# A change to a kernel

A Trainium2 kernel in raw Bass. Each change is traced through the code before it is run; then its result is given, and at the end why.

## The inputs

From the reference program:

~~~python
D_MODEL = 1024
BATCH = 1
SEQ = 1024
DEPTH = 1
DEC_BATCH = 8
DEC_SEQ = 16
PAST_LEN = 512
CHUNK = 64
SB_HEADS = 8
SB_HEAD_DIM = 64
SB_WIDTH = SB_HEADS * SB_HEAD_DIM
SB_Q_BLOCK = 128
HG_HEADS = 4
HG_KEY_DIM = 128
HG_VAL_DIM = 128
HG_KEY_WIDTH = HG_HEADS * HG_KEY_DIM
HG_VAL_WIDTH = HG_HEADS * HG_VAL_DIM
HG_BLOCK = 16
NORM_EPS = 1e-6
IN_SIZES = (SB_WIDTH, SB_WIDTH, SB_WIDTH, SB_WIDTH,
            HG_KEY_WIDTH, HG_KEY_WIDTH, HG_VAL_WIDTH, HG_VAL_WIDTH,
            D_MODEL, D_MODEL)
IN_WIDTH = sum(IN_SIZES)
kernel_name = 'stickbreak_hgrn2_streaming_step'
_drawn_inputs = setup_inputs
def setup_inputs(seed: int = 0) -> dict:
    key = jax.random.key(seed)
    ks = jax.random.split(key, 16)
    f32 = jnp.float32
    nrm = lambda k, shape: jax.random.normal(k, shape, f32)
    return {
        'x_prompt': nrm(ks[0], (BATCH, SEQ, D_MODEL)),
        'x_sample': nrm(ks[1], (DEC_BATCH, DEC_SEQ, D_MODEL)),
        'cache_sb_k': nrm(ks[2], (DEPTH, DEC_BATCH, PAST_LEN, SB_HEADS, SB_HEAD_DIM)),
        'cache_sb_v': nrm(ks[3], (DEPTH, DEC_BATCH, PAST_LEN, SB_HEADS, SB_HEAD_DIM)),
        'state_hgrn': 0.5 * nrm(ks[4], (DEPTH, DEC_BATCH, HG_HEADS, HG_KEY_DIM, HG_VAL_DIM)),
        'g_pre': 1.0 + 0.02 * nrm(ks[5], (DEPTH, D_MODEL)),
        'w_in': nrm(ks[6], (DEPTH, D_MODEL, IN_WIDTH)) * D_MODEL ** -0.5,
        'b_gate': 0.02 * nrm(ks[7], (DEPTH, 2 * D_MODEL)),
        'hg_lb_raw': 0.1 * nrm(ks[8], (DEPTH + 1, HG_KEY_WIDTH)),
        'hg_norm_g': 1.0 + 0.02 * nrm(ks[9], (DEPTH, HG_HEADS, HG_VAL_DIM)),
        'w_branch_a': nrm(ks[10], (DEPTH, SB_WIDTH, D_MODEL)) * SB_WIDTH ** -0.5,
        'w_branch_b': nrm(ks[11], (DEPTH, HG_VAL_WIDTH, D_MODEL)) * HG_VAL_WIDTH ** -0.5,
        'w_out': nrm(ks[12], (DEPTH, D_MODEL, D_MODEL)) * D_MODEL ** -0.5,
        'g_post': 1.0 + 0.02 * nrm(ks[13], (DEPTH, D_MODEL)),
    }
def setup_inputs(seed=0):
    import zlib
    import numpy as np
    out = dict(_drawn_inputs(seed))
    spreads = {}
    factors = {}
    for name, (base, spread) in spreads.items():
        noise = np.random.default_rng([zlib.crc32(name.encode()), seed]).standard_normal(out[name].shape)
        drawn = base * np.exp(spread * noise) if base else spread * noise
        out[name] = jnp.asarray(drawn.astype(out[name].dtype))
    for name, factor in factors.items():
        out[name] = (out[name] * factor).astype(out[name].dtype)
    return out
~~~

## The kernel

This version passes the check below. Parts that the changes do not touch are left out, as marked.

~~~python
from contextlib import ExitStack
import numpy as np
import concourse.bass as bass
from concourse import mybir
F32 = mybir.dt.float32
F32R = mybir.dt.float32r
ALU = mybir.AluOpType
ACT = mybir.ActivationFunctionType
P = 128
D = 1024
SEQ, STREAMS, DSEQ, PAST = 1024, 8, 16, 512
TOK = SEQ + STREAMS * DSEQ
WIN = 384
NW = TOK // WIN
KT_N = D // P
PAIRS = 4
DH = 64
QW = 512
# ... lines 19 to 21 left out
BIG = 3.0e38
# ... lines 23 to 28 stand in the diff
C1 = {"ident": (0, 128), "bgate": (128, 16), "lbraw": (144, 8), "hgn": (152, 4), "gpre": (156, 8), "gpost": (164, 8),
# ... lines 30 to 36 left out
STEPS = attention_steps()
assert len(STEPS) == NS
def diagonal(n):
    wd, j, _ = STEPS[n]
    return j >= 4 * wd
def first_col(n):
    wd, j, _ = STEPS[n]
# ... lines 44 to 64 left out
MERGE = [("gate", dm, kind) for dm in range(3) for kind in range(2)] + [("branch", dm, 0) for dm in range(3)]
# ... lines 66 to 74 left out
    what, dm, kind = MERGE[g - GATE_G0]
    assert what == "gate"
    return gate_window_no(dm, kind, 0)
GATE_B_SLOT = (8, 7, 6, 8, 7, 8, 7, 8)
def slot_user_before(dm, kind):
    slot = dm if kind == 0 else GATE_B_SLOT[dm]
    return max([d for d in range(dm) if GATE_B_SLOT[d] == slot], default=-1)
ROW_OF = (4, 5, 6, 3, 0, 1, 2, 7)
# ... lines 83 to 90 left out
    wd, j, _ = STEPS[n]
# ... lines 92 to 97 left out
SW = PAST + P
GROUPS = ((0, 4), (4, 8), (8, 9))
OUT_STEP = (5, 9, 10)
MS_STEP = (6, 10, 11)
STACK_STEPS = (9, 10, 11)
RELOAD_STEPS = (7, 9, 11)
def build(nc, xT, wch, ckT, cv, st, c1, c2, yT, okT, ov, osp, oss, spill):
    with ExitStack() as ctx:
        off = [0]
        base = nc.sbuf_base + (-nc.sbuf_base) % 32
# ... lines 108 to 113 left out
        def take(name, shape, dt=F32):
            o = off[0]
            off[0] += 4 * int(np.prod(shape[1:]))
            off[0] += (-off[0]) % 32
            return at(name, shape, dt, o), o
        def over(offset):
            o = [offset]
            def place(name, shape, dt=F32):
                t = at(name, shape, dt, o[0])
                o[0] += 4 * int(np.prod(shape[1:]))
                return t
            return place
        def sem(name):
            return ctx.enter_context(nc.semaphore(name))
        xh, _ = take("xh", [P, KT_N, TOK], F32R)
        xl, _ = take("xl", [P, KT_N, TOK], F32R)
# ... lines 130 to 136 left out
        k1, _ = take("k1", [P, C1_W])
        lbv, _ = take("lbv", [P, 5, 4])
        ngate, _ = take("ngate", [P, 16])
# ... lines 140 to 147 left out
        qT, kT, zA, v_nat, hq, kb, lf, i_nat, zB = stage
        QL = [at("QL0", [P, SEQ], F32R, slots_base), at("QL1", [P, SEQ], F32R, slots_base + 4 * TOK)]
        xres = at("xres", [P, KT_N, TOK], F32, slots_base)
        work = off[0]
        KT_, kt_o = take("KTc", [P, STREAMS, PAST])
        V_, v_o = take("Vc", [P, STREAMS, 4, P])
        KS = [at(f"KS{h}", [P, SEQ], F32R, v_o + 4 * SEQ * h) for h in range(2)]
        QS = [at(f"QS{h}", [P, SEQ], F32R, v_o + 4 * SEQ * (2 + h)) for h in range(2)]
        k2, _ = take("k2", [P, C2_W])
        qbd, _ = take("qbd", [P, STREAMS, 2, DSEQ])
        kTs, _ = take("kTs", [P, P])
        vs, _ = take("vs", [P, P])
        zAs, _ = take("zAs", [P, P])
        tmpT = [take(f"tmpT{i}", [P, WIN])[0] for i in range(2)]
        negtri_r, _ = take("negtri_r", [P, P], F32R)
# ... lines 163 to 169 stand in the diff
        SPH = [take(f"SPH{i}", [P, QW], F32R)[0] for i in range(2)]
        SPL = [take(f"SPL{i}", [P, QW], F32R)[0] for i in range(2)]
        RT = [take(f"RT{h}", [P, QW], F32R)[0] for h in range(2)]
# ... lines 173 to 179 stand in the diff
        As = place("As", [P, 5, 256])
# ... lines 181 to 197 stand in the diff
        place = over(work + 4 * (KT_N + 7) * TOK)
        attm = [place(f"attm{i}", [P, P]) for i in range(3)]
        OC, HSQ, HRS = (oc, oc, oc_s), (hsq, hsq, hsq_s), (hrs, hrs, hrs_s)
        place = over(kt_o)
        xw = [place(f"xw{w}", [P, KT_N, WIN]) for w in range(2)]
        xsq = [place(f"xsq{i}", [P, 2, WIN]) for i in range(2)]
        place = over(bt_o)
        xsa = [place("xsa0", [P, 2, WIN])]
# ... lines 206 to 208 left out
        place = over(work)
        gh = place("gh", [P, KT_N, TOK], F32R)
        graw = place("graw", [P, KT_N, TOK])
        gl = at("gl", [P, KT_N, TOK], F32R, work + 4 * KT_N * TOK)
        place = over(work)
# ... lines 214 to 216 left out
        bank = [ctx.enter_context(nc.psum_tensor(f"bank{i}", [P, 512], F32)) for i in range(8)]
        CH, Z, OB, TB, XB = bank[0:2], bank[2:5], bank[5], bank[6], bank[7]
# ... lines 219 to 223 left out
        ident = cst(C1, k1, "ident")
        bgate, lbraw, hgn, gpre, gpost, eps_col = (cst(C1, k1, n) for n in ("bgate", "lbraw", "hgn", "gpre", "gpost", "eps"))
        negtri, negones, causal, hgmask, hgmask_s, smask, reset, reset_s, rows4, rows8 = (
            cst(C2, k2, n) for n in ("negtri", "negones", "causal", "hgmask", "hgmask_s", "smask", "reset", "reset_s", "rows4", "rows8"))
# ... lines 228 to 244 left out
        s_te = sem("transposed_in_sbuf")
# ... lines 246 to 278 left out
        s_spA = sem("gated_a_spilled")
        s_spB = sem("gated_b_spilled")
        s_zs = sem("sample_scores")
# ... lines 282 to 287 left out
        s_as = sem("sample_weights")
        s_asm = sem("sample_weights_masked")
        s_ast = sem("sample_weights_turned")
# ... lines 291 to 293 left out
        s_os = sem("sample_values_added")
# ... lines 295 to 298 left out
        s_ge = sem("block_decay_log")
        s_EX = sem("decay_exp")
# ... lines 301 to 307 stand in the diff
        s_iml = sem("values_by_block_low")
        s_kt = sem("keys_transposed")
        s_kn = sem("keys_natural_high")
# ... lines 311 to 316 stand in the diff
        s_oc = sem("hgrn_out_copied")
# ... lines 318 to 325 left out
        s_so = sem("prompt_state_stored")
        s_sso = sem("sample_state_stored")
        s_gr = [sem(f"gated_reloaded{i}") for i in range(8)]
        s_gh = sem("gated_high")
        s_gl = sem("gated_low")
# ... lines 331 to 348 left out
        def need(eng, s, v):
            if v > 0:
                eng.wait_ge(s, v)
# ... lines 352 to 360 left out
        def attention_over(eng, p):
            need(eng, s_a, NS * (p + 1))
            need(eng, s_Sl, SUMS * (p + 1))
        def recurrence_over(eng, p, norm=True):
            need(eng, s_ss, 2 * (p + 1))
# ... lines 366 to 372 stand in the diff
        @block.sync
        def _(sp):
# ... lines 375 to 396 left out
            for p in range(PAIRS):
# ... lines 398 to 412 left out
                sp.dma_start(spill[p, :, 0:SEQ], zA[:, 0:SEQ]).then_inc(s_spA, 16)
                sp.wait_ge(s_zs, 3 * (p + 1))
                recurrence_over(sp, p - 1)
                sp.dma_start(S0s[:, :, :], st[p].rearrange("i c v -> c i v")).then_inc(s_S0l, 16)
                sp.wait_ge(s_gs, 2 * (p + 1))
                sp.dma_start(spill[p, :, SEQ:TOK], zAs[:, :]).then_inc(s_spA, 16)
                if p == PAIRS - 1:
                    sp.wait_ge(s_os, PAIRS)
                    sp.wait_ge(s_hki, PAIRS)
                    sp.wait_ge(s_hqd, PAIRS)
                    sp.wait_ge(s_spA, 32 * (PAIRS - 1))
                    for t in range(3):
# ... lines 425 to 432 stand in the diff
                sp.dma_start(oss[p].rearrange("i c v -> c i v"), S0s[:, :, :]).then_inc(s_sso, 16)
# ... lines 434 to 436 left out
            sp.wait_ge(s_h3, NT * PAIRS)
            sp.wait_ge(s_hm, 3 * PAIRS)
            sp.wait_ge(s_spA, 32 * PAIRS)
            sp.wait_ge(s_spB, 16 * PAIRS)
            for t in range(3, 8):
                sp.dma_start(graw[:, ROW_OF[t], :], spill[t]).then_inc(s_gr[t], 16)
            for g in range(39, 64):
                load_chunk(g)
            sp.wait_ge(s_ml, len(MERGED))
# ... lines 446 to 457 left out
        def _(pe):
# ... lines 459 to 504 left out
            for i12 in range(12):
# ... lines 506 to 510 left out
                if i12:
# ... lines 512 to 518 stand in the diff
                for n in range(B_STEPS):
                    if n < NS:
                        wd, j, h = STEPS[n]
                        c0, t = first_col(n), NS * p + n
                        if n == 0:
                            pe.wait_ge(s_qkh, 6 * (p + 1))
# ... lines 525 to 531 stand in the diff
                            need(pe, s_S, SUMS * p + sums_until(n - 4))
                        c0 = row_col(n)
                        keys, queries = slice(j * P, (j + 1) * P), slice(wd * QW + c0, (wd + 1) * QW)
# ... lines 535 to 583 left out
                for m in range(A_STEPS):
# ... lines 585 to 624 left out
                    if m >= 3:
# ... lines 626 to 629 left out
# ... lines 630 to 667 stand in the diff
                        if 2 <= c <= NT + 1:
# ... lines 669 to 690 stand in the diff
                                                         hq[:, SEQ + DSEQ * s:SEQ + DSEQ * s + DSEQ], start=False, stop=True,
                                                         skip_group_check=True)
                            i.then_inc(s_h3, 1)
                        if c in MS_STEP:
                            g = MS_STEP.index(c)
# ... lines 696 to 702 stand in the diff
# ... lines 703 to 759 left out
        def _(act):
# ... lines 761 to 860 left out
            def gated_high(t):
                act.wait_ge(s_gr[t], 16)
                nc.scalar.activation(gh[:, ROW_OF[t], :], graw[:, ROW_OF[t], :], ACT.Copy).then_inc(s_gh, 1)
# ... lines 864 to 905 left out
            for p in range(PAIRS):
# ... lines 907 to 947 left out
                for m in range(A_STEPS):
                    if m == 0:
                        parts = [(Es[:, :, PAST:SW], Z[2][:, 0:256].rearrange("r (g c) -> r g c", g=2))]
                        parts += [(Es[:, g, 0:PAST], Z[g][:, :]) for g in range(2)]
                        for r, (e, z) in enumerate(parts):
                            act.wait_ge(s_zs, 3 * p + r + 1)
# ... lines 954 to 961 stand in the diff
                        nc.scalar.activation(EQ[:, :], lf[:, :], ACT.Exp).then_inc(s_EX, 1)
                    if m == 1:
# ... lines 964 to 970 left out
                        nc.scalar.activation(As[:, 4, :], Z[2][:, 0:256], ACT.Copy).then_inc(s_ate, 1)
                    if m >= 3:
                        c = m - 3
# ... lines 974 to 980 stand in the diff
                                act.wait_ge(s_hm, 3 * p + g + 1)
                                need(act, s_hg1, 3 * p + min(g, 1))
                                nc.scalar.activation(HRS[g][:, 0:n], XB[:, 0:n], ACT.Ln, scale=-1.0 / P, bias=eps_col).then_inc(s_hl, 1)
# ... lines 984 to 994 left out
                    if p + 1 < PAIRS and m in STACK_STEPS:
                        high_parts(p + 1, STACK_STEPS.index(m))
                    for w12 in ended(A_PIECES[m]):
                        if p + 1 < PAIRS:
                            window_attention(p + 1, w12)
                        else:
                            window_gate(w12 // 6, w12 // 3 % 2, w12 % 3)
                    if p == PAIRS - 1 and m in RELOAD_STEPS:
                        gated_high(RELOAD_STEPS.index(m))
            for kind in range(2):
                for w in range(NW):
                    window_gate(2, kind, w)
                    for t in ((3, 4), (5,), (6,), (7,), (), ())[3 * kind + w]:
                        if t == 3:
                            recurrence_over(act, PAIRS - 1)
                            act.wait_ge(s_h3, NT * PAIRS)
                            act.wait_ge(s_sso, 16 * PAIRS)
                            act.wait_ge(s_so, 16 * PAIRS)
                        gated_high(t)
# ... lines 1014 to 1040 left out
        def _(dve):
# ... lines 1042 to 1049 left out
            def turned(idx, dst, waits):
                for s, v in waits:
                    need(dve, s, v)
                dve.wait_ge(s_tr, idx + 1)
                V.tensor_copy(dst, TB[:, 0:WIN]).then_inc(s_te, 1)
# ... lines 1055 to 1079 left out
                    split_weights(4 + 8 * p + c + 1)
# ... lines 1081 to 1087 stand in the diff
                                       ALU.min, ALU.mult).then_inc(s_asm, 1)
            def later_row(p, m):
                cols = slice(row_col(m), QW)
                row = zr[m % 4][0:1, cols]
                dve.wait_ge(s_a, NS * p + m + 1)
                V.tensor_tensor(row, ZB[m % 4][0:1, cols], row, ALU.subtract).then_inc(s_S, 1)
            def later_row_low(p, m):
                h, cols = STEPS[m][2], slice(row_col(m), QW)
# ... lines 1096 to 1108 stand in the diff
                V.tensor_tensor(gl[:, ROW_OF[t], :], r, gh[:, ROW_OF[t], :].bitcast(F32), ALU.subtract).then_inc(s_gl, 1)
# ... lines 1110 to 1157 left out
            for p in range(PAIRS):
# ... lines 1159 to 1162 left out
                for n in range(B_STEPS):
# ... lines 1164 to 1203 left out
                    if NS - 9 <= n < NS:
                        c = n - (NS - 9)
                        cols = slice(c * P, (c + 1) * P)
                        dve.wait_ge(s_lf, 3 * (p + 1))
# ... lines 1208 to 1214 stand in the diff
                        V.tensor_copy(bm[:, 0:NBLK], bp[:, :, BLK // 2 - 1]).then_inc(s_bmc, 1)
                        V.tensor_copy(bm[:, NBLK:], bs[:, :, DSEQ // 2 - 1]).then_inc(s_bmc, 1)
                        V.tensor_copy(be[:, 0:NBLK], bp[:, :, BLK - 1]).then_inc(s_bmc, 1)
                        V.tensor_copy(be[:, NBLK:], bs[:, :, DSEQ - 1]).then_inc(s_bmc, 1)
# ... lines 1219 to 1227 stand in the diff
                    for w12 in late:
# ... lines 1229 to 1233 left out
                for m in range(A_STEPS):
                    if m == 0:
# ... lines 1236 to 1242 left out
                        for g in range(2):
# ... lines 1244 to 1253 left out
                            V.tensor_tensor(CUs[:, g, 0:PAST], Z[g][:, :], CUs[:, g, 0:PAST], ALU.subtract)
# ... lines 1255 to 1271 stand in the diff
                        dve.wait_ge(s_S0l, 16 * (p + 1))
                        V.tensor_tensor(S0s[:, :, :], S0s[:, :, :], em[:, :, None].broadcast_to([P, STREAMS, P]), ALU.mult).then_inc(s_S0m, 1)
# ... lines 1274 to 1281 left out
                    if m >= 3:
                        c = m - 3
                        if c < NT:
                            dve.wait_ge(s_at, NT * p + c + 1)
                            if c >= 3:
# ... lines 1287 to 1311 stand in the diff
                                            ALU.mult).then_inc(s_ss1, 1)
                            dve.wait_ge(s_ss1, p + 1)
                            dve.wait_ge(s_KV, NT * (p + 1))
                            for half in range(2):
# ... lines 1316 to 1322 stand in the diff
                            n = P * (t1 - t0)
# ... lines 1324 to 1337 left out
                    else:
                        for w12 in ended(A_PIECES[m]):
                            if w12 % 3 == 0:
                                split_weights(32 + w12 // 3 + 1)
                        if m in RELOAD_STEPS:
                            gated_low(RELOAD_STEPS.index(m))
                if p + 1 < PAIRS:
                    for w12 in late:
                        turn_attention(p + 1, w12)
            def products(dm, w):
                n = 3 * dm + w
                cols = slice(w * WIN, (w + 1) * WIN)
# ... lines 1350 to 1358 left out
            for g in range(GATE_G0 + 4, OUT_G0):
                what, dm, kind = MERGE[g - GATE_G0]
                for w in range(NW):
# ... lines 1362 to 1367 left out
                            merged_low(7, 0)
                    if w == 0:
                        split_weights(g + 1)
                    if dm == 2 and what == "gate":
                        for t in ((3, 4), (5,), (6,), (7,), (), ())[3 * kind + w]:
                            gated_low(t)
            merged_low(7, 1)
            merged_low(7, 2)
            dve.wait_ge(s_u, 24)
# ... lines 1377 to 1391 left out
        def _(pool):
# ... lines 1393 to 1412 left out
            for p in range(PAIRS):
# ... lines 1414 to 1421 left out
                        window_recurrence(p, w12)
# ... lines 1423 to 1442 stand in the diff
            for dm in range(8):
                for w in range(NW):
                    cols = slice(w * WIN, (w + 1) * WIN)
# ... lines 1446 to 1494 left out
    out.extend(cols(branches, dm) for dm in range(3))
# ... lines 1496 to 1498 left out
    out.extend(cols(w_out, n) for n in range(8))
# ... lines 1500 to 1529 left out
    spill = nc.dram_tensor("gated", (2 * PAIRS, P, TOK), F32, kind="Internal").ap()
# ... lines 1531 to 1540 left out
~~~

## The check

Each version is built for the chip and then run in the instruction-level simulator with its race detector on. The run must end, and the outputs must be finite and agree with the reference within bounds. A version can fail by a data race, a semaphore race, a deadlock, NaN or inf, wrong values, a read of memory that it has not written, or a refusal by the build. The simulator fills memory that was never written with NaN and refuses most reads of bytes that still belong to an earlier tile.

## Change 1, to the kernel above

~~~diff
--- before.py
+++ after.py
@@ -23,6 +23,9 @@
 BLK = 32
 NBLK = SEQ // BLK
 NT = TOK // P
+NCH = SEQ // P
+HB = NCH * 2 * BLK
+F_END, F_HK, F_HQ, F_K, F_Q, F_ALL, F_START, F_W = 0, 40, 72, 104, 120, 136, 144, 160
 GATE_G0 = 4 * 2 * PAIRS
 OUT_G0 = GATE_G0 + 3 * 8
 OUT_W0 = 3 * (GATE_G0 + 2 * 8)
@@ -163,7 +166,9 @@
         rows_r, _ = take("rows_r", [P, P], F32R)
         bm, _ = take("bm", [P, NBLK + STREAMS])
         be, _ = take("be", [P, NBLK + STREAMS])
-        gg, _ = take("gg", [P, NBLK + STREAMS])
+        fac, _ = take("fac", [P, F_W])
+        gg = fac[:, F_END:F_END + NBLK + STREAMS]
+        halves, _ = take("halves", [P, 2 * NCH])
         em, _ = take("em", [P, STREAMS])
         bt_o = off[0]
         E = [take(f"E{i}", [P, QW])[0] for i in range(2)]
@@ -173,7 +178,6 @@
         zr = [take(f"zr{i}", [P, QW])[0] for i in range(4)]
         aw_o = off[0] + 4 * QW
         Aw = [take(f"Aw{i}", [P, QW])[0] for i in range(3)]
-        hrs_s, _ = take("hrs_s", [P, P])
         place = over(bt_o)
         Es = place("Es", [P, 2, SW])
         CUs = place("CUs", [P, 2, SW])
@@ -181,17 +185,27 @@
         EK = place("EK", [P, TOK])
         EQ = place("EQ", [P, TOK])
         Os = place("Os", [P, 256])
+        place = over(bt_o)
+        KB = place("KB", [P, HB + 2 * BLK])
+        QB = place("QB", [P, HB])
+        Q1 = place("Q1", [P, HB])
+        hrs_s = place("hrs_s", [P, P])
+        place = over(bt_o + 4 * 4 * SW)
+        imaskL = place("imaskL", [P, 8, P], F32R)
+        kendL = place("kendL", [P, P], F32R)
+        place = over(bt_o + 4 * (4 * SW + 5 * 256))
+        KA = place("KA", [P, SEQ])
+        place = over(bt_o + 4 * (4 * SW + 5 * 256 + TOK))
+        QA = place("QA", [P, SEQ])
         place = over(kt_o)
-        St = [place(f"St{i}", [P, P]) for i in range(8)]
-        kendH = [place(f"kendH{i}", [P, P], F32R) for i in range(2)]
+        St = [place(f"St{i}", [P, P]) for i in range(4)]
+        kn = [place(f"kn{i}", [P, P]) for i in range(2)]
+        kendH = place("kendH", [P, P], F32R)
         oc_s = place("oc_s", [P, P])
         hsq_s = place("hsq_s", [P, P])
         imaskH = place("imaskH", [P, 8, P], F32R)
         S0s = place("S0s", [P, STREAMS, P])
         oc = place("oc", [P, 4 * P])
-        place = over(bt_o)
-        imaskL = place("imaskL", [P, 8, P], F32R)
-        kendL = [place(f"kendL{i}", [P, P], F32R) for i in range(2)]
         place = over(aw_o)
         hsq = place("hsq", [P, 4 * P])
         hrs = place("hrs", [P, 4 * P])
@@ -301,7 +315,6 @@
         s_hqd = sem("queries_decayed")
         s_hki = sem("keys_grown")
         s_hke = sem("keys_to_block_end")
-        s_S0 = sem("state_zeroed")
         s_S0l = sem("state_loaded")
         s_S0m = sem("state_scaled")
         s_im = sem("values_by_block_high")
@@ -311,6 +324,7 @@
         s_knl = sem("keys_natural_low")
         s_at = sem("hgrn_scores")
         s_atm = sem("hgrn_scores_masked")
+        s_ato = sem("hgrn_block_pairs_copied")
         s_KV = sem("block_updates")
         s_ch = sem("state_step")
         s_h3 = sem("hgrn_out")
@@ -366,7 +380,7 @@
             if norm:
                 need(eng, s_hg, 3 * (p + 1))
             need(eng, s_gs, 2 * (p + 1))
-            need(eng, s_ch, NBLK * (p + 1))
+            need(eng, s_ch, NCH * (p + 1))
             need(eng, s_hki, p + 1)
             need(eng, s_hqd, p + 1)
         block = ctx.enter_context(nc.Block())
@@ -425,8 +439,8 @@
                         sp.dma_start(graw[:, ROW_OF[t], :], spill[t]).then_inc(s_gr[t], 16)
                 for g in range(8 + 8 * p + 3, 12 + 8 * p + 3):
                     load_chunk(g)
-                sp.wait_ge(s_ch, NBLK * (p + 1))
-                sp.dma_start(osp[p], St[NBLK % 8][:, :]).then_inc(s_so, 16)
+                sp.wait_ge(s_ch, NCH * (p + 1))
+                sp.dma_start(osp[p], St[NCH % 4][:, :]).then_inc(s_so, 16)
                 sp.wait_ge(s_hg, 3 * (p + 1))
                 sp.dma_start(spill[PAIRS + p], zB[:, :]).then_inc(s_spB, 16)
                 sp.wait_ge(s_ss, 2 * (p + 1))
@@ -512,7 +526,7 @@
                     turn_attention(0, i12 - 1)
             turn_attention(0, 11)
             for p in range(PAIRS):
-                need(pe, s_ch, NBLK * p)
+                need(pe, s_ch, NCH * p)
                 need(pe, s_atm, NT * p)
                 need(pe, s_ss, 2 * p)
                 late = []
@@ -525,7 +539,7 @@
                             pe.wait_ge(s_qkl, 6 * (p + 1))
                         if n == 3:
                             need(pe, s_kn, NT * p)
-                            need(pe, s_knl, NT * p)
+                            need(pe, s_knl, p)
                             need(pe, s_hl, 3 * p)
                         need(pe, s_a, t - 3)
                         if n >= 4:
@@ -630,38 +644,47 @@
                         for x in before:
                             product(8 + 8 * p + x // 9, x // 3 % 3, x % 3)
                         if c < NT:
-                            pe.wait_ge(s_hke, 2 * (p + 1))
+                            pe.wait_ge(s_hke, 7 * (p + 1))
                             need(pe, s_kn, NT * p + c)
-                            need(pe, s_knl, NT * p + c)
+                            need(pe, s_knl, p)
                             if c >= 7:
                                 pe.wait_ge(s_hl, 3 * p + 1)
-                            nc.tensor.transpose(XB[:, 0:P], lf[:, c * P:(c + 1) * P], ident).then_inc(s_kt, 1)
+                            cols = slice(c * P, (c + 1) * P)
+                            nc.tensor.transpose(XB[:, 0:P], KA[:, cols] if c < NCH else lf[:, cols], ident).then_inc(s_kt, 1)
                             pe.wait_ge(s_hqd, p + 1)
                             pe.wait_ge(s_hki, p + 1)
                             need(pe, s_atm, NT * p + c)
-                            nc.tensor.matmul(Z[2][:, 0:P], kb[:, c * P:(c + 1) * P], hq[:, c * P:(c + 1) * P],
-                                             start=True, stop=True).then_inc(s_at, 1)
+                            need(pe, s_ato, NCH * p + c)
+                            i = nc.tensor.matmul(Z[2][:, 0:P], kb[:, cols], hq[:, cols], start=True, stop=True)
+                            if c < NCH:
+                                h0 = 2 * BLK * c
+                                nc.tensor.matmul(Z[2][:, P:P + 64], lf[:, cols], Q1[:, h0:h0 + 64], start=True, stop=True)
+                                i = nc.tensor.matmul(Z[2][:, P + 64:2 * P], KB[:, h0:h0 + P], QB[:, h0:h0 + 64],
+                                                     start=True, stop=True)
+                            i.then_inc(s_at, 1)
                         for x in between:
                             product(8 + 8 * p + x // 9, x // 3 % 3, x % 3)
                         if 1 <= c <= NT:
                             b = c - 1
                             pe.wait_ge(s_kn, NT * p + b + 1)
-                            pe.wait_ge(s_im, NT * p + b + 1)
-                            pe.wait_ge(s_knl, NT * p + b + 1)
-                            pe.wait_ge(s_iml, NT * p + b + 1)
-                            if b < 8:
+                            if b < NCH:
+                                if b == 0:
+                                    pe.wait_ge(s_te, 6 * (p + 1))
                                 if b >= 2:
-                                    pe.wait_ge(s_ch, NBLK * p + 4 * (b - 1))
-                                updates = ((Z[b % 2], b % 2),)
+                                    pe.wait_ge(s_ch, NCH * p + b - 1)
+                                mm = nc.tensor.matmul(Z[b % 2][:, 0:P], kn[b % 2][:, :], i_nat[:, b * P:(b + 1) * P],
+                                                      start=True, stop=True)
                             else:
-                                pe.wait_ge(s_ch, NBLK * (p + 1))
-                                updates = ((Z[0], 0), (Z[1], 1))
-                            for bk, slot in updates:
-                                blocks = slice(4 * slot, 4 * slot + 4)
-                                for i, (keys, values) in enumerate(((kendH, imaskH), (kendH, imaskL), (kendL, imaskH))):
-                                    mm = nc.tensor.matmul(bk[:, :], keys[b % 2][:, :],
-                                                          values[:, blocks, :].rearrange("s b v -> s (b v)"),
-                                                          start=(i == 0), stop=(i == 2))
+                                pe.wait_ge(s_im, p + 1)
+                                pe.wait_ge(s_knl, p + 1)
+                                pe.wait_ge(s_iml, p + 1)
+                                pe.wait_ge(s_ch, NCH * (p + 1))
+                                for slot in range(2):
+                                    blocks = slice(4 * slot, 4 * slot + 4)
+                                    for i, (keys, values) in enumerate(((kendH, imaskH), (kendH, imaskL), (kendL, imaskH))):
+                                        mm = nc.tensor.matmul(Z[slot][:, :], keys[:, :],
+                                                              values[:, blocks, :].rearrange("s b v -> s (b v)"),
+                                                              start=(i == 0), stop=(i == 2))
                             mm.then_inc(s_KV, 1)
                         for x in after:
                             product(8 + 8 * p + x // 9, x // 3 % 3, x % 3)
@@ -669,22 +692,19 @@
                             b = c - 2
                             if b == 0:
                                 pe.wait_ge(s_gs, 2 * (p + 1))
-                                pe.wait_ge(s_S0, p + 1)
                             if b in (4, 8):
                                 pe.wait_ge(s_oc, 3 * p + b // 4)
                             pe.wait_ge(s_atm, NT * p + b + 1)
                             o0 = P * (b % 4)
-                            nc.tensor.matmul(OB[:, o0:o0 + P], i_nat[:, b * P:(b + 1) * P], attm[b % 3][:, :],
-                                             start=True, stop=True)
-                            if b < 8:
-                                for s in range(4):
-                                    nb = 4 * b + s
-                                    if nb:
-                                        pe.wait_ge(s_ch, NBLK * p + nb)
-                                    i = nc.tensor.matmul(OB[:, o0 + BLK * s:o0 + BLK * s + BLK], St[nb % 8][:, :],
-                                                         hq[:, nb * BLK:(nb + 1) * BLK], start=False, stop=True,
-                                                         skip_group_check=True)
-                            else:
+                            if b < NCH:
+                                pe.wait_ge(s_ato, NCH * p + b + 1)
+                            i = nc.tensor.matmul(OB[:, o0:o0 + P], i_nat[:, b * P:(b + 1) * P], attm[b % 3][:, :],
+                                                 start=True, stop=True)
+                            if 0 < b < NCH:
+                                pe.wait_ge(s_ch, NCH * p + b)
+                                i = nc.tensor.matmul(OB[:, o0:o0 + P], St[b % 4][:, :], QA[:, b * P:(b + 1) * P],
+                                                     start=False, stop=True, skip_group_check=True)
+                            elif b == NCH:
                                 pe.wait_ge(s_S0m, p + 1)
                                 for s in range(STREAMS):
                                     i = nc.tensor.matmul(OB[:, o0 + DSEQ * s:o0 + DSEQ * s + DSEQ], S0s[:, s, :],
@@ -696,7 +716,8 @@
                             n = P * (GROUPS[g][1] - GROUPS[g][0])
                             pe.wait_ge(s_hs, 3 * p + g + 1)
                             pe.wait_ge(s_kn, NT * p + (7 if g == 0 else 9))
-                            pe.wait_ge(s_knl, NT * p + (7 if g == 0 else 9))
+                            if g:
+                                pe.wait_ge(s_knl, p + 1)
                             if g:
                                 pe.wait_ge(s_hl, 3 * p + g)
                             nc.tensor.matmul(XB[:, 0:n], negones, HSQ[g][:, 0:n], start=True, stop=True).then_inc(s_hm, 1)
@@ -954,8 +975,11 @@
                             nc.scalar.activation(e, z, ACT.Exp).then_inc(s_Es, 1)
                             act.wait_ge(s_Es, 3 * p + r + 1)
                             nc.scalar.activation(e, e, ACT.Ln, bias=1.0).then_inc(s_Ls, 1)
-                        act.wait_ge(s_ge, 2 * (p + 1))
-                        nc.scalar.activation(gg[:, :], be[:, :], ACT.Exp).then_inc(s_EX, 1)
+                        act.wait_ge(s_ge, 9 * (p + 1))
+                        nc.scalar.activation(fac[:, 0:F_START], fac[:, 0:F_START], ACT.Exp).then_inc(s_EX, 1)
+                        nc.scalar.activation(fac[:, F_START:].rearrange("c (n r) -> c n r", r=2),
+                                             bm[:, 0:NBLK].rearrange("c (n r s) -> c n r s", r=2, s=2)[:, :, :, 1],
+                                             ACT.Exp).then_inc(s_EX, 1)
                         nc.scalar.activation(em[:, :], bm[:, NBLK:], ACT.Exp).then_inc(s_EX, 1)
                         act.wait_ge(s_A, 2 * (p + 1))
                         nc.scalar.activation(EK[:, :], lf[:, :], ACT.Exp, scale=-1.0).then_inc(s_EX, 1)
@@ -974,7 +998,13 @@
                         if c < NT:
                             act.wait_ge(s_kt, NT * p + c + 1)
                             need(act, s_KV, NT * p + c - 1 if c >= 2 else 0)
-                            nc.scalar.activation(kendH[c % 2][:, :], XB[:, 0:P], ACT.Copy).then_inc(s_kn, 1)
+                            nc.scalar.activation((kn[c % 2] if c < NCH else kendH)[:, :], XB[:, 0:P], ACT.Copy).then_inc(s_kn, 1)
+                            if c < NCH:
+                                a, z = attm[c % 3], Z[2]
+                                act.wait_ge(s_atm, NT * p + c + 1)
+                                nc.scalar.activation(a[0:32, 32:64], z[0:32, P:P + 32], ACT.Copy)
+                                nc.scalar.activation(a[64:96, 96:128], z[64:96, P + 32:P + 64], ACT.Copy)
+                                nc.scalar.activation(a[0:64, 64:128], z[0:64, P + 64:2 * P], ACT.Copy).then_inc(s_ato, 1)
                         for g in range(3):
                             if c == MS_STEP[g]:
                                 n = P * (GROUPS[g][1] - GROUPS[g][0])
@@ -1081,7 +1111,7 @@
             def turn_recurrence(p, w12):
                 c, w = divmod(w12, 3)
                 if c == 2:
-                    turned(6 * p + 3 + w, i_nat[:, w * WIN:(w + 1) * WIN], ((s_h3, NT * p), (s_im, NT * p)))
+                    turned(6 * p + 3 + w, i_nat[:, w * WIN:(w + 1) * WIN], ((s_h3, NT * p), (s_im, p)))
             def own_weights(p, g):
                 dve.wait_ge(s_as, 2 * p + g + 1)
                 V.scalar_tensor_tensor(Es[:, g, PAST:SW], Es[:, g, PAST:SW], BIG, smask[:, P * g:P * g + P],
@@ -1096,13 +1126,66 @@
                 dve.wait_ge(s_Sh, SUMS * p + sums_until(m))
                 V.tensor_tensor(RT[h][32:33, cols], zr[m % 4][0:1, cols], RT[h][0:1, cols].bitcast(F32),
                                 ALU.subtract).then_inc(s_Sl, 1)
-            def values_low(p, c):
-                dve.wait_ge(s_im, NT * p + c + 1)
-                blocks, rows, b0 = (4, rows4, 4 * (c % 2)) if c < 8 else (8, rows8, 0)
-                for b in range(blocks):
-                    i = V.scalar_tensor_tensor(imaskL[:, b0 + b, :], i_nat[:, c * P:(c + 1) * P], rows[:, b:b + 1],
-                                               imaskH[:, b0 + b, :].bitcast(F32), ALU.mult, ALU.subtract)
+            def values_low(p):
+                dve.wait_ge(s_im, p + 1)
+                for b in range(STREAMS):
+                    i = V.scalar_tensor_tensor(imaskL[:, b, :], i_nat[:, SEQ:TOK], rows8[:, b:b + 1],
+                                               imaskH[:, b, :].bitcast(F32), ALU.mult, ALU.subtract)
                 i.then_inc(s_iml, 1)
+            def block_factors(p):
+                def pairs(t, o):
+                    return t[:, o:o + NBLK].rearrange("c (n r) -> c n r", r=2)
+                def quarters(t, o, n):
+                    return t[:, o:o + n * NCH].rearrange("c (n r) -> c n r", r=n)
+                own, to_mid = pairs(be, 0), pairs(bm, 0)
+                end, hk, hq_ = pairs(fac, F_END), pairs(fac, F_HK), pairs(fac, F_HQ)
+                V.tensor_tensor(fac[:, F_END:F_END + NBLK + STREAMS], be[:, :], bm[:, :], ALU.subtract).then_inc(s_ge, 1)
+                V.tensor_tensor(halves[:, :], own[:, :, 0], own[:, :, 1], ALU.add).then_inc(s_ge, 1)
+                V.tensor_copy(hq_[:, :, 0], to_mid[:, :, 0]).then_inc(s_ge, 1)
+                V.tensor_tensor(hq_[:, :, 1], own[:, :, 0], to_mid[:, :, 1], ALU.add).then_inc(s_ge, 1)
+                dve.wait_ge(s_ge, 9 * p + 4)
+                V.tensor_copy(hk[:, :, 1], end[:, :, 1]).then_inc(s_ge, 1)
+                V.tensor_tensor(hk[:, :, 0], end[:, :, 0], own[:, :, 1], ALU.add).then_inc(s_ge, 1)
+                half = quarters(halves, 0, 2)
+                V.tensor_tensor(fac[:, F_ALL:F_ALL + NCH], half[:, :, 0], half[:, :, 1], ALU.add).then_inc(s_ge, 1)
+                V.tensor_tensor(quarters(fac, F_Q, 2), quarters(fac, F_HQ, 4)[:, :, 2:4],
+                                half[:, :, 0:1].broadcast_to([P, NCH, 2]), ALU.add).then_inc(s_ge, 1)
+                dve.wait_ge(s_ge, 9 * p + 6)
+                V.tensor_tensor(quarters(fac, F_K, 2), quarters(fac, F_HK, 4)[:, :, 0:2],
+                                half[:, :, 1:2].broadcast_to([P, NCH, 2]), ALU.add).then_inc(s_ge, 1)
+            def chunk_operands(p):
+                def blocks(t, n=4):
+                    return t[:, 0:n * BLK * NCH].rearrange("c (n r t) -> c n r t", r=n, t=BLK)
+                def scale(dst, src, o, n, lo, hi):
+                    f = fac[:, o:o + n * NCH].rearrange("c (n r) -> c n r", r=n)
+                    for r in range(lo, hi):
+                        i = V.tensor_tensor(dst(r), src(r), f[:, :, r - (lo if n == 2 else 0), None].broadcast_to([P, NCH, BLK]),
+                                            ALU.mult)
+                    return i
+                k, q = blocks(kb), blocks(hq)
+                dve.wait_ge(s_hki, p + 1)
+                scale(lambda r: blocks(KA)[:, :, r, :], lambda r: k[:, :, r, :], F_K, 2, 0, 2)
+                scale(lambda r: blocks(KA)[:, :, r, :], lambda r: k[:, :, r, :], F_HK, 4, 2, 4).then_inc(s_hke, 1)
+                for r in (0, 2):
+                    i = V.tensor_tensor(blocks(lf)[:, :, r, :], k[:, :, r, :],
+                                        fac[:, F_END:F_END + NBLK].rearrange("c (n r) -> c n r", r=4)[:, :, r, None].broadcast_to([P, NCH, BLK]),
+                                        ALU.mult)
+                i.then_inc(s_hke, 1)
+                V.tensor_tensor(lf[:, SEQ:TOK].rearrange("c (n t) -> c n t", t=DSEQ), kb[:, SEQ:TOK].rearrange("c (n t) -> c n t", t=DSEQ),
+                                gg[:, NBLK:, None].broadcast_to([P, STREAMS, DSEQ]), ALU.mult).then_inc(s_hke, 1)
+                dve.wait_ge(s_ast, 3 * (p + 1))
+                dve.wait_ge(s_as, 2 * (p + 1))
+                scale(lambda r: blocks(KB, 2)[:, :, r, :], lambda r: k[:, :, r, :], F_HK, 4, 0, 2)
+                V.memset(KB[:, HB:], 0.0).then_inc(s_hke, 1)
+                dve.wait_ge(s_hqd, p + 1)
+                for r in range(2):
+                    i = V.tensor_tensor(blocks(Q1, 2)[:, :, r, :], q[:, :, 2 * r + 1, :],
+                                        fac[:, F_START:F_W].rearrange("c (n r) -> c n r", r=2)[:, :, r, None].broadcast_to([P, NCH, BLK]),
+                                        ALU.mult)
+                i.then_inc(s_hke, 1)
+                scale(lambda r: blocks(QB, 2)[:, :, r - 2, :], lambda r: q[:, :, r, :], F_HQ, 4, 2, 4).then_inc(s_hke, 1)
+                scale(lambda r: blocks(QA)[:, :, r, :], lambda r: q[:, :, r, :], F_HQ, 4, 0, 2)
+                scale(lambda r: blocks(QA)[:, :, r, :], lambda r: q[:, :, r, :], F_Q, 2, 2, 4).then_inc(s_hke, 1)
             def gated_low(t):
                 dve.wait_ge(s_gh, t + 1)
                 r = graw[:, ROW_OF[t], :]
@@ -1208,7 +1291,7 @@
                         V.tensor_tensor_scan(lf[:, cols], reset if c < 8 else reset_s, lf[:, cols], 0.0,
                                              ALU.mult, ALU.add).then_inc(s_scan, 1)
                     if n == NS:
-                        need(dve, s_EX, 4 * p)
+                        need(dve, s_EX, 5 * p)
                         dve.wait_ge(s_scan, NT * (p + 1))
                         bp = lf[:, 0:SEQ].rearrange("c (n t) -> c n t", t=BLK)
                         bs = lf[:, SEQ:TOK].rearrange("c (n t) -> c n t", t=DSEQ)
@@ -1219,9 +1302,7 @@
                         dve.wait_ge(s_bmc, 4 * (p + 1))
                         V.tensor_tensor(bp, bp, bm[:, 0:NBLK, None].broadcast_to([P, NBLK, BLK]), ALU.subtract).then_inc(s_A, 1)
                         V.tensor_tensor(bs, bs, bm[:, NBLK:, None].broadcast_to([P, STREAMS, DSEQ]), ALU.subtract).then_inc(s_A, 1)
-                        V.tensor_tensor(be[:, :], be[:, :], bm[:, :], ALU.subtract).then_inc(s_ge, 1)
-                        dve.wait_ge(s_ge, 2 * p + 1)
-                        V.tensor_tensor(be[:, 0:NBLK - 1], be[:, 0:NBLK - 1], bm[:, 1:NBLK], ALU.add).then_inc(s_ge, 1)
+                        block_factors(p)
                     for w12 in late:
                         turn_recurrence(p, w12)
                     late = ended(B_PIECES[n])
@@ -1255,17 +1336,10 @@
                             V.tensor_tensor(CUs[:, g, PAST:SW], Z[2][:, P * g:P * g + P], CUs[:, g, PAST:SW],
                                             ALU.subtract).then_inc(s_cs, 1)
                         own_weights(p, 1)
-                        dve.wait_ge(s_zs, 3 * (p + 1))
-                        need(dve, s_so, 16 * p)
-                        V.memset(St[0][:, :], 0.0).then_inc(s_S0, 1)
                     if m == 1:
-                        dve.wait_ge(s_EX, 4 * (p + 1))
+                        dve.wait_ge(s_EX, 5 * (p + 1))
                         V.tensor_tensor(kb[:, :], kb[:, :], EK[:, :], ALU.mult).then_inc(s_hki, 1)
-                        dve.wait_ge(s_hki, p + 1)
-                        V.tensor_tensor(lf[:, 0:SEQ].rearrange("c (n t) -> c n t", t=BLK), kb[:, 0:SEQ].rearrange("c (n t) -> c n t", t=BLK),
-                                        gg[:, 0:NBLK, None].broadcast_to([P, NBLK, BLK]), ALU.mult).then_inc(s_hke, 1)
-                        V.tensor_tensor(lf[:, SEQ:TOK].rearrange("c (n t) -> c n t", t=DSEQ), kb[:, SEQ:TOK].rearrange("c (n t) -> c n t", t=DSEQ),
-                                        gg[:, NBLK:, None].broadcast_to([P, STREAMS, DSEQ]), ALU.mult).then_inc(s_hke, 1)
+                        chunk_operands(p)
                     if m == 2:
                         dve.wait_ge(s_os, p + 1)
                         V.tensor_copy(Os[:, :], OB[:, 0:256]).then_inc(s_oso, 1)
@@ -1287,25 +1361,22 @@
                                 dve.wait_ge(s_h3, NT * p + c - 2)
                             V.scalar_tensor_tensor(attm[c % 3][:, :], Z[2][:, 0:P], BIG, hgmask if c < 8 else hgmask_s,
                                                    ALU.min, ALU.mult).then_inc(s_atm, 1)
-                            dve.wait_ge(s_kn, NT * p + c + 1)
-                            if c >= 2:
-                                dve.wait_ge(s_KV, NT * p + c - 1)
-                            V.tensor_tensor(kendL[c % 2][:, :], XB[:, 0:P], kendH[c % 2][:, :].bitcast(F32),
-                                            ALU.subtract).then_inc(s_knl, 1)
-                            if c < 8:
-                                values_low(p, c)
+                            if c == NCH:
+                                dve.wait_ge(s_kn, NT * (p + 1))
+                                V.tensor_tensor(kendL[:, :], XB[:, 0:P], kendH[:, :].bitcast(F32), ALU.subtract).then_inc(s_knl, 1)
                         if 1 <= c <= 8:
                             b = c - 1
                             dve.wait_ge(s_KV, NT * p + b + 1)
                             if b == 0:
-                                dve.wait_ge(s_S0, p + 1)
-                            for s in range(4):
-                                n = 4 * b + s
-                                need(dve, s_ch, NBLK * p + n)
-                                if n >= 7:
-                                    dve.wait_ge(s_h3, NT * p + (n - 7) // 4 + 1)
-                                V.scalar_tensor_tensor(St[(n + 1) % 8][:, :], St[n % 8][:, :], gg[:, n:n + 1],
-                                                       Z[b % 2][:, s * P:(s + 1) * P], ALU.mult, ALU.add).then_inc(s_ch, 1)
+                                V.tensor_copy(St[1][:, :], Z[0][:, 0:P]).then_inc(s_ch, 1)
+                            else:
+                                dve.wait_ge(s_ch, NCH * p + b)
+                                if b == 3:
+                                    need(dve, s_so, 16 * p)
+                                if b >= 3:
+                                    dve.wait_ge(s_h3, NT * p + b - 2)
+                                V.scalar_tensor_tensor(St[(b + 1) % 4][:, :], St[b % 4][:, :], fac[:, F_ALL + b:F_ALL + b + 1],
+                                                       Z[b % 2][:, 0:P], ALU.mult, ALU.add).then_inc(s_ch, 1)
                         if c == NT + 1:
                             dve.wait_ge(s_h3, NT * (p + 1))
                             V.tensor_tensor(S0s[:, :, :], S0s[:, :, :], gg[:, NBLK:, None].broadcast_to([P, STREAMS, P]),
@@ -1316,7 +1387,7 @@
                                 s = S0s[:, 4 * half:4 * half + 4, :].rearrange("c i v -> c (i v)")
                                 V.tensor_tensor(s, Z[half][:, :], s, ALU.add).then_inc(s_ss, 1)
                         if c == 8:
-                            values_low(p, c)
+                            values_low(p)
                         if c in MS_STEP:
                             g = MS_STEP.index(c)
                             t0, t1 = GROUPS[g]
@@ -1423,20 +1494,13 @@
                 attention_over(pool, p)
                 for m in range(A_STEPS):
                     if m == 1:
-                        pool.wait_ge(s_EX, 4 * (p + 1))
+                        pool.wait_ge(s_EX, 5 * (p + 1))
                         G.tensor_tensor(hq[:, :], hq[:, :], EQ[:, :], ALU.mult).then_inc(s_hqd, 1)
-                    if 2 <= m < NT + 2:
-                        c = m - 2
-                        blocks, rows = (4, rows4) if c < 8 else (8, rows8)
-                        if c == 0:
-                            pool.wait_ge(s_te, 6 * (p + 1))
-                            pool.wait_ge(s_zs, 3 * (p + 1))
-                        if c >= 2:
-                            pool.wait_ge(s_KV, NT * p + (c - 1 if c < 8 else 8))
-                        b0 = 4 * (c % 2)
-                        G.tensor_tensor(imaskH[:, b0:b0 + blocks, :],
-                                        i_nat[:, None, c * P:(c + 1) * P].broadcast_to([P, blocks, P]),
-                                        rows[:, :, None].broadcast_to([P, blocks, P]), ALU.mult).then_inc(s_im, 1)
+                    if m == 4:
+                        pool.wait_ge(s_te, 6 * (p + 1))
+                        pool.wait_ge(s_zs, 3 * (p + 1))
+                        G.tensor_tensor(imaskH[:, :, :], i_nat[:, None, SEQ:TOK].broadcast_to([P, STREAMS, P]),
+                                        rows8[:, :, None].broadcast_to([P, STREAMS, P]), ALU.mult).then_inc(s_im, 1)
                     if p + 1 < PAIRS:
                         for w12 in ended(A_PIECES[m]):
                             window_attention(p + 1, w12)
~~~

### Trace

1. The diff, in order.
 - Constants: NCH = 8, HB = 8·2·32 = 512, and the factor columns of `fac` (160 words).
 - Takes: `gg` becomes a view of `fac`. `halves` (16) is added and `hrs_s` loses its own take.
 - Overlays: KB, QB, Q1 and hrs_s go at bt_o, imaskL and kendL over As, KA over EK, QA over EQ. St shrinks to 4 and kn/kendH replace the kendH pair in the kt_o area.
 - Semaphores: s_S0 goes and s_ato arrives. s_ch counts 8 per pair, s_hke 7, s_ge 9, s_EX 5, and s_im, s_iml and s_knl 1.
 - SP: the `osp` store takes `St[NCH % 4]`.
 - PE: a KA transpose, three score matmuls into Z[2], one update matmul per chunk, and one QA matmul into OB.
 - ACT: the `fac` exponentials, the kn copy and three copies into attm.
 - DVE: `block_factors`, `chunk_operands`, one state step per chunk, and low parts only for the sample chunk.
 - Pool: one imaskH write, at m == 4.

2. Factor arithmetic. `block_factors` increments s_ge as END 1, halves 2, hq_ 3 and 4, hk 5 and 6, ALL 7, Q 8, K 9. The wait `9 * p + 4` precedes the readers of END, halves and HQ. The wait `9 * p + 6` precedes K's read of HK. The ranges 0..40, 40..72, 72..104, 104..120, 120..136 and 136..144 are all written before `fac[:, 0:F_START]` is exponentiated. F_START reads bm blocks 1 and 3 of each chunk, shape [P,8,2] on both sides. Counts agree with `9 * (p + 1)`.

3. Counts. s_EX gets fac, start, em, EK and EQ: five. s_hke gets KA, lf blocks 0/2, lf sample, the KB memset, Q1, QB and QA: seven, as PE awaits.

4. Do the score pieces land correctly? lf keys of block 0 against Q1 column group 0 give `a[0:32, 32:64]`, and block 2 against group 1 gives `a[64:96, 96:128]`. KB for chunk 7 reads columns 448..576, and `KB[:, HB:]` is zeroed. The three Z[2] matmuls use disjoint columns and nothing accumulates later, so clearing the bank's bits is harmless: the Trainium skill's PSUM page says `first_mm` clears bits, not data.

5. Z[2] and attm ordering. ACT waits `s_atm` c+1, so it follows DVE's bank read and attm write. The next scores wait for both s_atm and s_ato. The OB matmul waits s_ato for b < 8. DVE reuses `attm[c % 3]` after s_h3 = 9p + c − 2. These close.

6. State ring. b = 0 writes St[1], b = 3 writes St[0] after s_so, and b = 4 writes St[1] after s_h3 ≥ 9p + 2, the matmul that read it. b = 7 writes St[0] after s_h3 ≥ 9p + 5, and SP stores St[0]. Z[b % 2] is reused at b ≥ 2 after s_ch ≥ 8p + b − 1. No cycle through the ring's s_h3 wait: for it DVE at c = 8 needs PE's c = 6. The removed memset took a wait on s_zs with it. St[1]'s write now follows s_KV, whose matmul waited for ACT's kn copy, which came after ACT's s_zs waits.

7. kn slots: ACT at c ≥ 2 waits s_KV 9p + c − 1, which is the matmul b = c − 2. kt_o area: 4·128 + 2·128 + 128 + 256 + 1024 + 1024 + 512 = 3712 words, inside KTc's 4096.

8. Overlays at bt_o, in words. Es is 0..1280, CUs 1280..2560, As 2560..3840, EK 3840..4992, EQ 4992..6144. KB/QB/Q1/hrs_s fill 0..1728, written after s_ast and s_as. imaskL and kendL fill 2560..3712, after DVE's s_os wait. KA is 3840..4864, written after `dve.wait_ge(s_hki, p + 1)`. QA is 4992..6016, written after s_hqd. Each follows the last reader of the tile beneath.

9. Who else treats As, EK and EQ as dead after s_os, s_hki and s_hqd? SP does, in the last pair: `sp.wait_ge(s_os, PAIRS)`, `sp.wait_ge(s_hki, PAIRS)`, `sp.wait_ge(s_hqd, PAIRS)`, `sp.wait_ge(s_spA, 32 * (PAIRS - 1))`, then `sp.dma_start(graw[:, ROW_OF[t], :], spill[t])` for t = 0..2, rows 4, 5, 6. Does that area meet KA and QA?

10. Addresses in words from `work`. graw follows gh: 8·1152 = 9216. Row 4 is 13824..14976, row 5 is 14976..16128, row 6 is 16128..17280. Before bt_o stand KTc and Vc (8192), k2, qbd 256, kTs/vs/zAs 384, tmpT 768, negtri_r and rows_r 256, and bm/be/fac/halves/em 264. That is 10120 plus k2. C2_W is left out. From the uses, k2 holds seven constants apparently 128 wide, smask 256 and rows 4 + 8, near 1164, so bt_o is near 11284. KA is then about 15124..16148 (rows 5 and 6), QA about 16276..17300 (row 6), and imaskL about 13844..14868 (row 4). Even with k2 at zero, KA starts at 13960, inside row 4. Any C2_W below 3320 leaves KA meeting these rows.

11. Does anything hold the DMA until PE has finished with KA and QA? SP's printed earlier waits, s_zs and s_gs, concern the sample attention. PE itself waits s_gs before its first OB matmul at c = 2, so s_gs fires with most of the recurrence ahead. None of the waits is s_kt, s_h3 or s_KV; `sp.wait_ge(s_ch, NCH * (p + 1))` comes only after the reloads are issued. At p = 3, PE still has `transpose(XB[:, 0:P], KA[:, cols])` to issue through c = 7 and `QA[:, b * P:(b + 1) * P]` through c = 9. SP's writes to those bytes are therefore unordered with PE's reads.

12. imaskL is written by DVE at c = 8, m = 11, over row 4. ACT reads that row at m = 7, and `gated_low` writes gl, which aliases graw, there. Row 4's gl values would be overwritten later by imaskL. In the old version imaskL sat at bt_o and ended at 1024 + 256 words, below row 4, and EK/EQ were dead at these waits.

13. Remaining places. attm starts at 17280, and QA's estimated end of 17300 touches attm[0] by some 20 words. That would damage chunk 7's last queries in every pair, but it depends on the unseen C2_W. hrs_s now lies in SPH[1]; which engine calls `recurrence_over` with norm=False is left out. Space grows by 640 + 64 − 160 − 512 = 32 bytes, small. New operands: fp32 SBUF tiles on DVE and PE, and ACT partition starts 0 and 64; no illegal one was found.

14. Ranking. The reload of graw rows 4..6 in pair 3 against the live KA and QA has no ordering on any schedule, and its overlap holds for any plausible constant width. Wrong values (row 4's gl, the possible QA/attm overlap) would show only when outputs are compared. The race detector should report SP's DMA against PE's reads of KA or QA first.

Verdict before the run: it fails with a data race (chance of passing: 5 in 100).

### Result

The version read memory that it had not written, or went out of bounds.

~~~text
RuntimeError: Attempt to read data for sbuf tensor QA_131 (id: 89) accessed memory that's potentially conflicting with
  - attm0_146 (line 116, 
~~~

## Trying a fix

Step 13: `QA_131` runs past word 17280, where `attm0_146` starts; the message is cut after "line 116,". Placing `QA` directly behind `KA` clears `attm`. Steps 9 to 12's reload is moved behind the recurrence. `hrs_s`, likely racing with the next pair's `SPH[1]`, moves behind `oc`.

~~~diff
--- before.py
+++ after.py
@@ -190,5 +190,4 @@
         QB = place("QB", [P, HB])
         Q1 = place("Q1", [P, HB])
-        hrs_s = place("hrs_s", [P, P])
         place = over(bt_o + 4 * 4 * SW)
         imaskL = place("imaskL", [P, 8, P], F32R)
@@ -196,5 +195,4 @@
         place = over(bt_o + 4 * (4 * SW + 5 * 256))
         KA = place("KA", [P, SEQ])
-        place = over(bt_o + 4 * (4 * SW + 5 * 256 + TOK))
         QA = place("QA", [P, SEQ])
         place = over(kt_o)
@@ -207,4 +205,5 @@
         S0s = place("S0s", [P, STREAMS, P])
         oc = place("oc", [P, 4 * P])
+        hrs_s = place("hrs_s", [P, P])
         place = over(aw_o)
         hsq = place("hsq", [P, 4 * P])
@@ -431,11 +430,4 @@
                 sp.wait_ge(s_gs, 2 * (p + 1))
                 sp.dma_start(spill[p, :, SEQ:TOK], zAs[:, :]).then_inc(s_spA, 16)
-                if p == PAIRS - 1:
-                    sp.wait_ge(s_os, PAIRS)
-                    sp.wait_ge(s_hki, PAIRS)
-                    sp.wait_ge(s_hqd, PAIRS)
-                    sp.wait_ge(s_spA, 32 * (PAIRS - 1))
-                    for t in range(3):
-                        sp.dma_start(graw[:, ROW_OF[t], :], spill[t]).then_inc(s_gr[t], 16)
                 for g in range(8 + 8 * p + 3, 12 + 8 * p + 3):
                     load_chunk(g)
@@ -453,5 +445,5 @@
             sp.wait_ge(s_spA, 32 * PAIRS)
             sp.wait_ge(s_spB, 16 * PAIRS)
-            for t in range(3, 8):
+            for t in range(8):
                 sp.dma_start(graw[:, ROW_OF[t], :], spill[t]).then_inc(s_gr[t], 16)
             for g in range(39, 64):
@@ -1030,10 +1022,8 @@
                         else:
                             window_gate(w12 // 6, w12 // 3 % 2, w12 % 3)
-                    if p == PAIRS - 1 and m in RELOAD_STEPS:
-                        gated_high(RELOAD_STEPS.index(m))
             for kind in range(2):
                 for w in range(NW):
                     window_gate(2, kind, w)
-                    for t in ((3, 4), (5,), (6,), (7,), (), ())[3 * kind + w]:
+                    for t in ((0, 1, 2, 3, 4), (5,), (6,), (7,), (), ())[3 * kind + w]:
                         if t == 3:
                             recurrence_over(act, PAIRS - 1)
@@ -1411,6 +1401,4 @@
                             if w12 % 3 == 0:
                                 split_weights(32 + w12 // 3 + 1)
-                        if m in RELOAD_STEPS:
-                            gated_low(RELOAD_STEPS.index(m))
                 if p + 1 < PAIRS:
                     for w12 in late:
@@ -1441,5 +1429,5 @@
                         split_weights(g + 1)
                     if dm == 2 and what == "gate":
-                        for t in ((3, 4), (5,), (6,), (7,), (), ())[3 * kind + w]:
+                        for t in ((0, 1, 2, 3, 4), (5,), (6,), (7,), (), ())[3 * kind + w]:
                             gated_low(t)
             merged_low(7, 1)
~~~

`QA` then ends at word 5888 from `bt_o`, about 100 words short of `attm`, and is written after both `s_hki` and `s_hqd`. All eight reloads follow `s_h3`, `s_ss` and `s_hg`, while `s_gh` and `s_gl` keep their order and totals. `hrs_s` ends at word 3840 of KTc's 4096. The risk is a left-out wait that expects the first three reloads earlier, or a race among unseen lines that the first fault hid. Chance of passing: 70 in 100.

The patched version passed the check.

The run confirms that `QA` now clears `attm`; the patched version was not run on a chip. The reload move closes the unordered accesses of steps 9 to 12, but gives up overlapping the first three reloads with the last pair's recurrence. Neither it nor the `hrs_s` move was tested alone. The latter is a guess at left-out lines, its need unproven. `RELOAD_STEPS` has no printed use left.

## Why change 1 failed

The stated check refuses most reads of bytes that belong to another tile. Before the change attm0 likely also touched the last 16 words of EQ, but EQ was dead by then: the score matmul waits for s_hqd, and DVE writes attm after s_at. A chip would be harmed: by the code's own order, chunk 7's last queries would be masked scores when PE reads them (not run).

The trace in hindsight. Step 13 met the very pair, then set it aside as resting on the unseen C2_W, and step 14 filed it under wrong values. It assumed that such an overlap shows only in outputs, although the stated check refuses most reads of bytes held by another tile. It also ignored time: the overlap bites in pair 0, while the early reloads run only `if p == PAIRS - 1`. Step 10 dropped the rounding in `take`; with it bt_o is likely 11288 and the overlap 24 words. Step 8 checked only the tiles that QA replaced, not the fixed address of `attm`, which starts just below QA's end.

The reload fault of steps 9 to 12 follows from the printed waits and the likely bt_o, though no run showed it: rows 5 and 6 of graw meet KA, row 6 meets QA, and row 4 meets imaskL. The patched version does not have it, since all eight loads follow `sp.wait_ge(s_h3, NT * PAIRS)`.

To carry over. When a change lengthens a tile's life or shifts an overlay base, add up its end, rounding included, against tiles placed at fixed addresses, and where both tiles are live at once, rank the overlap by the first pair in which its bytes are read.
